# A change to a kernel

A Trainium2 kernel in Tile. Each change is traced through the code before it is run; then its result is given, and at the end why.

## The inputs

From the reference program:

~~~python
D_MODEL = 1024
BATCH = 1
SEQ = 1024
DEPTH = 1
MLA_HEADS = 8
QK_NOPE = 64
QK_ROPE = 32
V_HEAD = 64
Q_LORA = 256
KV_LORA = 128
ROPE_THETA = 10000.0
Q_BLOCK = 128
MLA_WIDTH = MLA_HEADS * V_HEAD
RWKV_HEADS = 8
RWKV_HEAD = 64
RWKV_WIDTH = RWKV_HEADS * RWKV_HEAD
DECAY_LORA = 64
A_LORA = 64
GATE_LORA = 128
GN_EPS = 64e-5
N_BRANCHES = 2
MIX_WIDTH = MLA_WIDTH + RWKV_WIDTH
FFN_HIDDEN = 2816
CONV_WIDTH = 3
NORM_EPS = 1e-6
MLA_COLS = Q_LORA + KV_LORA + QK_ROPE
RWKV_COLS = 3 * RWKV_WIDTH + A_LORA + 2 * DECAY_LORA + 2 * GATE_LORA
GATE_COLS = N_BRANCHES * D_MODEL
IN_COLS = MLA_COLS + RWKV_COLS + GATE_COLS
N_MIXERS = 4
D_FF = 4 * D_MODEL
RMS_EPS = 1e-6
CONV_KERNEL = 31
SHORT_CONV = 3
FOX_HEADS = 16
FOX_HEAD_DIM = D_MODEL // FOX_HEADS
GLA_HEADS = 4
GLA_DK = D_MODEL // 2
GLA_DV = D_MODEL
GLA_DK_HEAD = GLA_DK // GLA_HEADS
GLA_DV_HEAD = GLA_DV // GLA_HEADS
GLA_GATE_RANK = 16
GLA_TAU = 16.0
GLA_CHUNK = 64
_drawn_inputs = setup_inputs
def setup_inputs(seed=0):
    out = dict(first_inputs(seed))
    for name, value in second_inputs(seed + 1).items():
        if name != "x":
            out[name + "_2"] = value
    return out
def setup_inputs(seed=0):
    import zlib
    import numpy as np
    out = dict(_drawn_inputs(seed))
    spreads = {}
    factors = {'b_gate': 3.178,
     'q_a_norm_g': 8.0,
     'kv_a_norm_g': 8.0,
     'qn_norm_g': 8.0,
     'qr_norm_g': 8.0,
     'kn_norm_g': 8.0,
     'kr_norm_g': 8.0,
     'w2': 64.0,
     'a0': 14.144,
     'ln_x_b': 30.069,
     'ffn_conv_b': 19.98,
     'a_b_in_2': 67.212,
     'a_conv_b_2': 59.531,
     'a_ln_b_2': 86.914,
     'a_b_out_2': 60.801,
     'a2': 3.703,
     'k_k': 24.317,
     'k_a': 8.0,
     'r_k': 4.833,
     'ln_x_g': 8.0,
     'norm_ffn_g': 5.502,
     'mix_norm_2': 26.4,
     'mlp_norm_2': 3.738,
     'a_ln_g_2': 32.294}
    for name, (base, spread) in spreads.items():
        noise = np.random.default_rng([zlib.crc32(name.encode()), seed]).standard_normal(out[name].shape)
        drawn = base * np.exp(spread * noise) if base else spread * noise
        out[name] = __import__('jax').numpy.asarray(drawn.astype(out[name].dtype))
    for name, factor in factors.items():
        out[name] = (out[name] * factor).astype(out[name].dtype)
    return out
~~~

## The kernel

This version passes the check below. Parts that the changes do not touch are left out, as marked.

~~~python
import math
from itertools import zip_longest
import numpy as np
import concourse.bass as bass
import concourse.tile as tile
from concourse import mybir
F32 = mybir.dt.float32
F32R = mybir.dt.float32r
BF16 = mybir.dt.bfloat16
I32 = mybir.dt.int32
AF = mybir.ActivationFunctionType
ALU = mybir.AluOpType
AX = mybir.AxisListType
PSUM = bass.MemoryType.PSUM
DRAM = bass.MemoryType.DRAM
S = 1024
D = 1024
NF = 22
NM = 32
TAPS = 31
NAT = 2
# ... lines 22 to 27 stand in the diff
_n = 0
for _name, _w in [
    ("g_mix", 8), ("g_ffn", 8), ("g_mix2", 8), ("g_mlp", 8), ("b_gate", 16), ("q_a", 2), ("kv_a", 1),
    ("qn", 1), ("kn", 1), ("mup", 16), ("mun", 16), ("a0", 4), ("k_k", 4), ("k_a", 4), ("r_k", 4),
    ("fw", 66), ("fb", 22), ("ab_in", 16), ("cw", 248), ("cb", 8), ("al_g", 8), ("al_b", 8),
]:
    PAR[_name] = (_n, _w)
    _n += _w
NPAR = _n
CON = {"ident": 0, "trif": 128, "trib": 256, "maskf": 384, "maskb": 512, "bones": 640, "invf": 768, "rev": 784}
NCON = 912
BRO = {"qr": (0, 32), "kr": (32, 32), "lng": (64, 512), "lnb": (576, 512)}
NBRO = 1088
def bc(ap, shape):
    return ap.to_broadcast(shape)
class Builder:
    def __init__(self, tc, d):
        self.tc = tc
        self.nc = tc.nc
        self.d = d
    def pool(self, name, bufs=1, space=None):
        kw = {"name": name, "bufs": bufs, "reuse_waits": "tile"}
        if space is not None:
            kw["space"] = space
            if space == DRAM:
                kw.pop("reuse_waits")
        return self.tc.tile_pool(**kw)
    def par(self, name, i=0, p0=0, p1=128):
        o, _ = PAR[name]
        return self.par_t[p0:p1, o + i:o + i + 1]
    def con(self, name, w=128):
        o = CON[name]
        return self.con_t[:, o:o + w]
    def act(self, out, in_, func=AF.Copy, scale=1.0, bias=None, accum=None):
        kw = {}
        if bias is not None:
            kw["bias"] = bias
        if accum is not None:
            kw["accum_out"] = accum
        self.nc.scalar.activation(out=out, in_=in_, func=func, scale=scale, **kw)
    def consts(self):
        nc, d = self.nc, self.d
        cp = self.cp
        self.con_t = cp.tile([128, NCON], F32, name="con_t")
        nc.sync.dma_start(out=self.con_t, in_=d["con"])
        self.par_t = cp.tile([128, NPAR], F32, name="par_t")
        nc.sync.dma_start(out=self.par_t, in_=d["par"])
        self.eps = cp.tile([128, 2], F32, name="eps")
        nc.vector.memset(self.eps[:, 0:1], 1e-6)
        nc.vector.memset(self.eps[:, 1:2], 64e-5)
# ... lines 78 to 90 stand in the diff
        mm(ps, lh, rh, start=first, stop=False)
        mm(ps, lh, rl, start=False, stop=False)
        mm(ps, ll, rh, start=False, stop=last)
    def lin_cm(self, ps, hl, acts, half, k0=0, w0=0):
        n = len(acts)
        for k in range(n):
            a = acts[k][half]
            c = (w0 + k) * 128
            self.mm3(ps, hl[:, 0, c:c + 128], hl[:, 1, c:c + 128], a[:, 0, :], a[:, 1, :], k == 0, k == n - 1)
    def lin_tm(self, ps, hls, acts, i, c0, w):
        n = len(acts)
        half, j = divmod(i, 4)
        t = slice(j * 128, (j + 1) * 128)
        for k in range(n):
            a = acts[k][half]
# ... lines 106 to 116 stand in the diff
                                           op0=ALU.mult, op1=ALU.subtract)
    def rsqrt(self, tp, v, scale, eps, shape, tag, eng=None, op=ALU.add):
        eng = eng or self.nc.vector
        a, b, r = [tp.tile(shape, F32, name=tag + n, tag=tag + n, bufs=2) for n in "abr"]
        eng.tensor_scalar(out=a, in0=v, scalar1=scale, scalar2=eps, op0=ALU.mult, op1=op)
        i = lambda t: t.bitcast(I32)
        eng.tensor_scalar(out=i(r), in0=i(a), scalar1=-0.5, scalar2=float(0x5F375A86), op0=ALU.mult, op1=ALU.add)
        for _ in range(3):
            eng.tensor_tensor(out=b, in0=r, in1=r, op=ALU.mult)
            eng.tensor_tensor(out=b, in0=b, in1=a, op=ALU.mult)
            eng.tensor_scalar(out=b, in0=b, scalar1=-0.5, scalar2=1.5, op0=ALU.mult, op1=ALU.add)
            eng.tensor_tensor(out=r, in0=r, in1=b, op=ALU.mult)
        return r
    def norm(self, xs, gname, actp, tmp, tag="act", bufs=4):
        nc = self.nc
        acts = [[None, None] for _ in range(8)]
        for half in range(2):
            xn = []
            for j in range(4):
                x = xs(4 * half + j) if callable(xs) else xs[4 * half + j]
                junk = tmp.tile([128, 1024], BF16, name="junk", tag="junk", bufs=1)
                ss = tmp.tile([128, 1], F32, name="ss", tag="ss", bufs=4)
                self.act(junk, x, AF.Square, accum=ss)
                r = self.rsqrt(tmp, ss, 1.0 / D, 1e-6, [128, 1], "nr")
                t = tmp.tile([128, 1056], F32, name="t4", tag="t4", bufs=bufs)[:, :1024]
                nc.vector.tensor_scalar(out=t, in0=x, scalar1=r, scalar2=None, op0=ALU.mult)
                xn.append(t)
            for k in range(8):
                ps = self.ps.tile([128, 512], F32, name="ps", tag="ps")
                for j in range(4):
                    nc.tensor.transpose(ps[:, j * 128:(j + 1) * 128], xn[j][:, k * 128:(k + 1) * 128], self.ident)
                a = actp.tile([128, 2, 512], F32R, name="act", tag=tag)
                self.split(ps, a, self.par(gname, k))
                acts[k][half] = a
        return acts
    def phase_in(self):
        nc, d = self.nc, self.d
        with self.pool("inact", 16) as actp, self.pool("intmp") as tmp, \
                self.pool("inps", 4, PSUM) as self.ps, self.pool("raw", 2) as self.wraw:
            al = tmp.tile([128, 16], F32, name="al")
            self.al = al
            o, _ = PAR["mup"]
            nc.vector.tensor_tensor(out=al, in0=self.par_t[:, o:o + 16], in1=self.par_t[:, o + 16:o + 32], op=ALU.add)
            nc.vector.tensor_scalar(out=al, in0=al, scalar1=-1.0, scalar2=1.0, op0=ALU.mult, op1=ALU.add)
            self.alo = tmp.tile([128, 1024], F32, name="alo")
            with self.pool("whl", 4) as self.whl, self.pool("prep") as tp:
                self.t4 = lambda: tp.tile([128, 1056], F32, name="t4", tag="t4", bufs=6)
                big = []
                def xs(i):
                    if i % 3 == 0:
                        big.append(tp.tile([128, 3072], F32, name="xl", tag="qk", bufs=2))
# ... lines 168 to 170 left out
                self.acts = self.norm(xs, "g_mix", actp, tp, bufs=6)
                work = self.mla_work(tp)
                for _ in self.in_first(tp):
                    next(work, None)
                for _ in work:
                    pass
            with self.pool("whl", 3) as self.whl, self.pool("strm") as tp:
                self.t4 = lambda: tp.tile([128, 1056], F32, name="t4", tag="t4", bufs=9)
                self.in_streams(tp)
    def in_tile(self, m):
        nc = self.nc
        hl = self.weight(self.d["w_r"][m])
        cp = self.t4()
        nc.gpsimd.memset(cp[:, 0:1], 0.0)
        nc.gpsimd.memset(cp[:, 1025:1026], 0.0)
        for half in range(2):
            ps = self.ps.tile([128, 512], F32, name="ps", tag="ps")
            self.lin_cm(ps, hl, self.acts, half)
            self.act(cp[:, 1 + 512 * half:513 + 512 * half], ps)
        u = self.t4()[:, :1024]
        nc.vector.tensor_scalar(out=u, in0=cp[:, 1:1025], scalar1=self.al[:, m:m + 1], scalar2=None, op0=ALU.mult)
        nc.vector.scalar_tensor_tensor(out=u, in0=cp[:, 0:1024], scalar=self.par("mup", m), in1=u,
                                       op0=ALU.mult, op1=ALU.add)
        nc.vector.scalar_tensor_tensor(out=u, in0=cp[:, 2:1026], scalar=self.par("mun", m), in1=u,
                                       op0=ALU.mult, op1=ALU.add)
# ... lines 196 to 198 left out
    def in_first(self, tp):
        nc, d = self.nc, self.d
        bank = self.bank
        for dr in range(2):
# ... lines 203 to 211 left out
            for i in range(8):
                c = slice(i * 128, i * 128 + 128)
                ps = bank()
                nc.tensor.matmul(ps, u[:, c], w2, start=True, stop=True)
                sg = tp.tile([128, 512], F32, name="sg", tag="t2", bufs=4)
                self.act(sg, ps, AF.Sigmoid)
                ps = bank()
                for p in range(4):
                    nc.tensor.matmul(ps[:, p * 128:p * 128 + 128], sg[:, p * 128:p * 128 + 128], tri, start=True, stop=True)
# ... lines 221 to 224 left out
        for dr in range(2):
            u = self.in_tile(14 + dr)
            self.act(u, u, AF.Sigmoid)
# ... lines 228 to 232 left out
    def in_gate(self, m):
        hl = self.weight(self.d["w_g"][m])
        g = self.t4()[:, :1024]
        for half in range(2):
            ps = self.ps.tile([128, 512], F32, name="ps", tag="ps")
            self.lin_cm(ps, hl, self.acts, half)
            self.act(g[:, half * 512:half * 512 + 512], ps, AF.Sigmoid, bias=self.par("b_gate", m))
        self.nc.sync.dma_start(out=self.gates[m], in_=g)
    def in_streams(self, tp):
        rk = self.in_rk(0)
        m = 8
        for p in range(4):
# ... lines 245 to 252 left out
            for _ in range((1, 1, 2, 4)[p]):
# ... lines 254 to 258 left out
    def in_keys(self, tp, p, r, k):
        nc, d = self.nc, self.d
        tt, ts, stt = nc.vector.tensor_tensor, nc.vector.tensor_scalar, nc.vector.scalar_tensor_tensor
        bank = self.bank
        sel = self.con("bones")[:, 0:128:64]
        hs = lambda t, j: t[:, j * 512:j * 512 + 512]
        t4 = lambda: self.t4()[:, :1024]
        a2 = tp.tile([128, 128], F32, name="a2", tag="a2", bufs=1)
        nc.sync.dma_start(out=a2[64:128], in_=d["a2"][:, p * 128:p * 128 + 128])
        A = t4()
        for j in range(2):
            ps = bank()
            nc.tensor.matmul(ps, a2[64:128], hs(self.alo, j)[64:128], start=True, stop=True)
            self.act(hs(A, j), ps, AF.Sigmoid, bias=self.par("a0", p))
        kk = t4()
        self.act(kk, k, AF.Square, scale=self.par("k_k", p))
        ps = bank()
        for i in range(8):
            nc.tensor.matmul(ps[:, 2 * i:2 * i + 2], kk[:, i * 128:(i + 1) * 128], sel, start=True, stop=True)
        rs = self.rsqrt(tp, ps[:, 0:16], 1.0, 1e-24, [128, 16], "kr", op=ALU.max)
        for j in range(2):
            ps = bank(4, 128)
            for i in range(4):
                for h in range(2):
                    c = 8 * j + 2 * i + h
                    nc.tensor.matmul(ps[h * 64:h * 64 + 64, i], bc(rs[:, c:c + 1], [128, 64]), self.ident, start=True, stop=True)
# ... lines 285 to 287 left out
        ts(out=km, in0=A, scalar1=1.0, scalar2=self.par("k_a", p), op0=ALU.subtract, op1=ALU.mult)
        stt(out=km, in0=km, scalar=1.0, in1=k, op0=ALU.add, op1=ALU.mult)
        tt(out=A, in0=kk, in1=A, op=ALU.mult)
        rk = k
        stt(out=rk, in0=r, scalar=self.par("r_k", p), in1=km, op0=ALU.mult, op1=ALU.mult)
        ps = bank()
# ... lines 294 to 297 left out
    def in_pair(self, tp, p, r, kk, bv, km):
        nc = self.nc
        tt, stt = nc.vector.tensor_tensor, nc.vector.scalar_tensor_tensor
        pool = nc.gpsimd
        hb = lambda h: slice(h * 64, h * 64 + 64)
        for dr in range(2):
            step = -1 if dr else 1
            aa = tp.tile([128, 16, 64], F32, name="aa", tag="aa", bufs=2)
            for c0 in (0, 8):
                ch = lambda t: t[:, c0 * 64:c0 * 64 + 512].rearrange("p (c t) -> p c t", t=64)
                rows = slice(15 - c0, None if c0 else 7, -1) if dr else slice(c0, c0 + 8)
# ... lines 309 to 342 left out
    def in_value(self, p):
# ... lines 344 to 347 left out
        for dr in range(2):
            step = -1 if dr else 1
# ... lines 350 to 365 left out
    def in_inv(self, tp, p):
        nc = self.nc
        tt = nc.vector.tensor_tensor
# ... lines 369 to 371 left out
        pr = tp.tile([128, 256], F32, name="pr", tag="pr")
# ... lines 373 to 418 left out
        for half in range(2):
# ... lines 420 to 463 left out
        eng.tensor_tensor(out=t1, in0=w[0], in1=w[1], op=ALU.subtract)
        eng.tensor_tensor(out=t2, in0=w[2], in1=w[3], op=ALU.add)
# ... lines 466 to 470 left out
        eng.tensor_tensor(out=t1, in0=w[0], in1=w[1], op=ALU.subtract)
        eng.tensor_tensor(out=t2, in0=w[2], in1=w[3], op=ALU.add)
    def mla_prep(self, tp, cm, half):
        nc = self.nc
        tt = nc.vector.tensor_tensor
# ... lines 476 to 480 left out
        for j, (a, n) in enumerate(parts):
            ss = tp.tile([128, 4], F32, name="ss3", tag="ss3", bufs=2)
            for i in range(0, 4, 2):
                sq = tp.tile([128, 512], F32, name="sqq", tag="t2", bufs=4)[:, :2 * n].rearrange("p (i e) -> p i e", e=n)
                self.act(sq, cm[:, i:i + 2, a:a + n], AF.Square)
                nc.vector.tensor_reduce(out=ss[:, i:i + 2], in_=sq, axis=AX.X, op=ALU.add)
            rs = self.rsqrt(tp, ss, 1.0 / n, 1e-6, [128, 4], "cr")
            tt(out=cm[:, :, a:a + n], in0=cm[:, :, a:a + n], in1=bc(rs[:, :, None], [128, 4, n]), op=ALU.mult)
        kr = cm[:, :, 384:416]
        o, _ = BRO["kr"]
        tt(out=kr, in0=kr, in1=bc(bro[:, None, o:o + 32], [128, 4, 32]), op=ALU.mult)
        self.rope(nc.vector, kr, cos, sin, tp, 4)
        yield
        acts = []
# ... lines 495 to 507 left out
        for i in range(4):
# ... lines 509 to 521 left out
            for j, (t, a, n) in enumerate(((q, 0, 64), (q, 64, 32), (k, 0, 64))):
                sq = tp.tile([128, 512], F32, name="sqq", tag="t2", bufs=4)[:, :8 * n].rearrange("p (h e) -> p h e", e=n)
# ... lines 524 to 526 left out
        rs = self.rsqrt(tp, qss, 1.0, 1e-6, [128, 4, 8, 3], "qr")
        o, _ = BRO["qr"]
        for i in range(4):
            for j, (t, a, n) in enumerate(((q, 0, 64), (q, 64, 32), (k, 0, 64))):
                eng = nc.gpsimd if n == 32 else nc.vector
# ... lines 532 to 558 left out
    def attn_load(self, h, ap):
        nc = self.nc
        raw = lambda: ap.tile([128, 512], F32, name="lq", tag="lq", bufs=2)
# ... lines 562 to 574 left out
    def attn_sums(self, h, ap, pp):
        nc = self.nc
        tt = nc.vector.tensor_tensor
# ... lines 578 to 591 left out
        tt(out=mn, in0=nm[:, :, 0], in1=nm[:, :, 1], op=ALU.min)
        tt(out=w, in0=bc(mn[:, :, None], [128, 8, 2]), in1=nm, op=ALU.subtract)
        self.act(w, w, AF.Exp)
        tt(out=w, in0=w, in1=es, op=ALU.mult)
        sm = ap.tile([128, 8], F32, name="sm", tag="sm", bufs=2)
        tt(out=sm, in0=w[:, :, 0], in1=w[:, :, 1], op=ALU.add)
        self.act(sm, sm, AF.Ln)
        tt(out=sm, in0=mn, in1=sm, op=ALU.subtract)
        ps = pp.tile([128, 512], F32, name="as", tag="as", bufs=NAS)
# ... lines 601 to 603 left out
        tt(out=ls[:, 1], in0=ps[0:8, 0:128], in1=ls[:, 0].bitcast(F32), op=ALU.subtract)
        for j in range(2):
            nc.sync.dma_start(out=qT[96:97, j, :].bitcast(F32), in_=ls[:, j].bitcast(F32))
    def attn_out(self, h, v, ap, pp):
        nc = self.nc
        tt = nc.vector.tensor_tensor
        qT, kT = self.qk[h % 2]
        for half in range(2):
            c = slice(half * 512, half * 512 + 512)
            acc = pp.tile([128, 512], F32, name="acc", tag="acc", bufs=1)
# ... lines 614 to 655 left out
    def rw_prep(self, g, rp, tp):
        nc = self.nc
        tt = nc.vector.tensor_tensor
        hb = lambda h: slice(h * 64, h * 64 + 64)
        bank = lambda *s: self.rpp.tile([128] + list(s), F32, name="sm", tag="sm", bufs=NSM)
        T = lambda n: rp.tile([128, 2, 2, 4, 64], F32, name=n, tag=n, bufs=2)
        def load(t, src, q=slice(None)):
# ... lines 663 to 692 left out
    def rw_scan(self, g, tp, Z, lh, ab, bkt, tb):
        nc = self.nc
        pp = self.rpp
        tt = nc.vector.tensor_tensor
# ... lines 697 to 705 left out
        for i in range(2):
# ... lines 707 to 721 left out
            if g < 7 or i == 0:
# ... lines 723 to 725 left out
                tt(out=zt, in0=px, in1=zs, op=ALU.add)
                pb = bc(self.pe[:, :, 2 * g + i, :, None], [128, 2, 4, 64])
                if i == 0:
                    for h in range(2):
                        (tt if h else pool.tensor_tensor)(out=Z[h][hb(h), 1], in0=zt[hb(h)], in1=pb[hb(h)], op=ALU.mult)
# ... lines 731 to 737 left out
    def rw_out(self, od, tiles, g, tp, bank):
        nc = self.nc
        tt = nc.vector.tensor_tensor
        pool = nc.gpsimd
        sm = tp.tile([128, 2, 8], F32, name="gs", tag="gs", bufs=2)
        va = tp.tile([128, 2, 8], F32, name="va", tag="va", bufs=2)
        for dr in range(2):
            nc.vector.tensor_reduce(out=sm[:, dr], in_=od[dr], axis=AX.X, op=ALU.add)
            pool.tensor_scalar(out=sm[:, dr], in0=sm[:, dr], scalar1=1.0 / 64, scalar2=None, op0=ALU.mult)
            tt(out=od[dr], in0=od[dr], in1=bc(sm[:, dr, :, None], [128, 8, 64]), op=ALU.subtract)
            s2 = tp.tile([128, 8, 64], F32, name="s2", tag="s2")
            self.act(s2, od[dr], AF.Square)
            nc.vector.tensor_reduce(out=va[:, dr], in_=s2, axis=AX.X, op=ALU.add)
        rs = self.rsqrt(tp, va, 1.0 / 64, 64e-5, [128, 2, 8], "gr", pool)
        for dr in range(2):
            rows = slice(tiles[dr] * 128, tiles[dr] * 128 + 128)
            tt(out=od[dr], in0=od[dr], in1=bc(rs[:, dr, :, None], [128, 8, 64]), op=ALU.mult)
            y = od[dr].rearrange("p h e -> p (h e)")
            o, _ = BRO["lng"]
            tt(out=y, in0=y, in1=self.bro[:, o:o + 512], op=ALU.mult)
            vn = tp.tile([128, 8, 64], F32, name="vn", tag="vn")
            nc.sync.dma_start(out=vn.rearrange("p h e -> p (h e)"), in_=self.vt[rows, :])
            pool.tensor_tensor(out=vn, in0=vn, in1=bc(self.bon[:, tiles[dr], :, None], [128, 8, 64]), op=ALU.mult)
            o, _ = BRO["lnb"]
            tt(out=y, in0=y, in1=self.bro[:, o:o + 512], op=ALU.add)
            tt(out=od[dr], in0=od[dr], in1=vn, op=ALU.add)
            gl = tp.tile([128, 128], F32, name="gl", tag="gl")
            nc.sync.dma_start(out=gl, in_=self.dglo[dr][:, rows])
            pg = bank(512)
            nc.tensor.matmul(pg, gl, self.g2[:, dr], start=True, stop=True)
            tt(out=y, in0=y, in1=pg, op=ALU.mult)
            if g < 4:
                nc.sync.dma_start(out=self.obt[rows, :], in_=y)
                continue
            ot = tp.tile([128, 512], F32, name="ot", tag="vn")
            nc.sync.dma_start(out=ot, in_=self.obt[rows, :])
            pool.tensor_tensor(out=y, in0=y, in1=ot, op=ALU.add)
            po = bank(4, 128)
            for p in range(4):
                nc.tensor.transpose(po[:, p], y[:, p * 128:p * 128 + 128], self.ident)
            ob = tp.tile([128, 4, 128], F32, name="obs", tag="s2")
            self.act(ob, po)
            nc.sync.dma_start(out=self.obb[:, rows].rearrange("(q p) t -> p q t", p=128), in_=ob)
    def phase_mix(self):
        nc, d = self.nc, self.d
        tt = nc.vector.tensor_tensor
        with self.pool("xact", 1) as actp, self.pool("xtmp") as tmp, self.pool("raw", 4) as self.wraw, \
                self.pool("whl", 5) as self.whl, self.pool("xps", 8, PSUM) as pp:
            self.ps = pp
            for i in range(8):
                nc.sync.dma_start(out=self.R[i], in_=d["x"][i * 128:(i + 1) * 128, :])
            for half in range(2):
                hc = slice(half * 512, half * 512 + 512)
                oa = []
                for k in range(8):
                    src = self.oab if k < 4 else self.obb
                    t = tmp.tile([128, 512], F32, name="o", tag="o", bufs=3)
                    nc.sync.dma_start(out=t, in_=src[(k % 4) * 128:(k % 4) * 128 + 128, hc])
                    a = actp.tile([128, 2, 512], F32R, name="oact", tag="oact", bufs=12)
                    self.split(t, a)
                    oa.append([a, a])
                gm = []
                for m in range(8):
                    hl = self.weight(d["w_o"][m])
                    y = []
                    for b in range(2):
                        g = tmp.tile([128, 512], F32, name="gt", tag="gt", bufs=4)
                        nc.sync.dma_start(out=g, in_=self.gates[b * 8 + m][:, hc])
                        ps = pp.tile([128, 512], F32, name="ps", tag="ps")
                        self.lin_cm(ps, hl, oa[4 * b:4 * b + 4], 0, w0=4 * b)
                        tt(out=g, in0=ps, in1=g, op=ALU.mult)
                        y.append(g)
                    nc.gpsimd.tensor_tensor(out=y[0], in0=y[0], in1=y[1], op=ALU.add)
                    a = actp.tile([128, 2, 512], F32R, name="gact", tag="gact", bufs=10)
                    self.split(y[0], a)
                    gm.append(a)
                self.rows_k_outer(gm, d["w_merge"], half)
    def rows_k_outer(self, acts, w, half):
        nc = self.nc
        ps = [[self.ps.tile([128, 512], F32, name="ps", tag="ps") for _ in range(2)] for _ in range(4)]
        for k in range(8):
            hl = self.weight(w[k])
            a = acts[k]
            for i in range(4):
                t = slice(i * 128, i * 128 + 128)
                for n in range(2):
                    c = slice(n * 512, n * 512 + 512)
                    self.mm3(ps[i][n], a[:, 0, t], a[:, 1, t], hl[:, 0, c], hl[:, 1, c], k == 0, k == 7)
        for i in range(4):
            r = self.R[4 * half + i]
            for n in range(2):
                c = slice(n * 512, n * 512 + 512)
                nc.vector.tensor_tensor(out=r[:, c], in0=ps[i][n], in1=r[:, c], op=ALU.add)
    def down(self, hid, ws, last=False):
        nc = self.nc
        for i in range(8):
            for n in range(2):
                ps = self.ps.tile([128, 512], F32, name="ps", tag="ps")
                self.lin_tm(ps, [(w, 0) for w in ws], hid, i, n * 512, 512)
                r = self.R[i][:, n * 512:n * 512 + 512]
                nc.vector.tensor_tensor(out=r, in0=ps, in1=r, op=ALU.add)
            if last:
                nc.sync.dma_start(out=self.d["out"][i * 128:(i + 1) * 128, :], in_=self.R[i])
    def phase_ffn(self):
        nc, d = self.nc, self.d
        tt, ts, stt = nc.vector.tensor_tensor, nc.vector.tensor_scalar, nc.vector.scalar_tensor_tensor
        BL = 3
        with self.pool("fact", 1) as actp, self.pool("ftmp") as tmp, self.pool("raw", 3) as self.wraw, \
                self.pool("whl", 5) as self.whl, self.pool("fps", 8, PSUM) as self.ps:
            acts = self.norm(self.R, "g_ffn", _Tag(actp, 22), tmp)
            for j0 in range(0, NF, BL):
                hid, ws = [], []
                for j in range(j0, min(NF, j0 + BL)):
                    wg = self.weight(d["w_gate"][j])
                    cp = tmp.tile([128, 1056], F32, name="t4", tag="t4", bufs=4)
                    nc.gpsimd.memset(cp[:, 0:1], 0.0)
                    nc.gpsimd.memset(cp[:, 1025:1026], 0.0)
                    for half in range(2):
                        ps = self.ps.tile([128, 512], F32, name="ps", tag="ps")
                        self.lin_cm(ps, wg, acts, half)
                        self.act(cp[:, 1 + 512 * half:513 + 512 * half], ps)
                    t = tmp.tile([128, 1056], F32, name="t4", tag="t4", bufs=4)[:, :1024]
                    w = lambda i: self.par("fw", i * NF + j)
                    ts(out=t, in0=cp[:, 1:1025], scalar1=w(1), scalar2=self.par("fb", j), op0=ALU.mult, op1=ALU.add)
                    stt(out=t, in0=cp[:, 0:1024], scalar=w(0), in1=t, op0=ALU.mult, op1=ALU.add)
                    stt(out=t, in0=cp[:, 2:1026], scalar=w(2), in1=t, op0=ALU.mult, op1=ALU.add)
                    self.act(t, t, AF.Silu)
                    wu = self.weight(d["w_up"][j])
                    hh = []
                    for half in range(2):
                        c = slice(half * 512, half * 512 + 512)
                        ps = self.ps.tile([128, 512], F32, name="ps", tag="ps")
                        self.lin_cm(ps, wu, acts, half)
                        tt(out=t[:, c], in0=ps, in1=t[:, c], op=ALU.mult)
                        a = actp.tile([128, 2, 512], F32R, name="act", tag="act", bufs=22)
                        self.split(t[:, c], a)
                        hh.append(a)
                    hid.append(hh)
                for j in range(j0, min(NF, j0 + BL)):
                    ws.append(self.weight(d["w_down"][j]))
# ... lines 878 to 951 stand in the diff
        BL = 3
        with self.pool("gact", 1) as actp, self.pool("gtmp") as tmp, self.pool("raw", 3) as self.wraw, \
                self.pool("whl", 5) as self.whl, self.pool("gps", 8, PSUM) as self.ps:
            acts = self.norm(self.R, "g_mlp", _Tag(actp, 22), tmp)
            for j0 in range(0, NM, BL):
                hid, ws = [], []
                js = range(j0, min(NM, j0 + BL))
                for j in js:
                    w = self.weight(d["w1"][j])
                    hh = []
                    for half in range(2):
                        ps = self.ps.tile([128, 512], F32, name="ps", tag="ps")
                        self.lin_cm(ps, w, acts, half)
                        t = tmp.tile([128, 512], F32, name="t", tag="t", bufs=3)
                        self.act(t, ps, AF.Relu)
                        stt(out=t, in0=ps, scalar=0.0, in1=t, op0=ALU.max, op1=ALU.mult)
                        a = actp.tile([128, 2, 512], F32R, name="act", tag="act", bufs=22)
                        self.split(t, a)
                        hh.append(a)
                    hid.append(hh)
                for j in js:
                    ws.append(self.weight(d["w2m"][j]))
                self.down(hid, ws, j0 + BL >= NM)
class _Tag:
    def __init__(self, pool, bufs):
        self.pool, self.bufs = pool, bufs
    def tile(self, shape, dtype, name, tag):
        return self.pool.tile(shape, dtype, name=name, tag=tag, bufs=self.bufs)
INS = ["x", "onez", "pos", "par", "bro", "con", "w_mla", "w_r", "w_g", "w_uq", "w_ukv", "w2", "a2", "g2", "w_o", "w_merge",
       "w_gate", "w_up", "w_down", "a_in", "a_out", "a_bo", "w1", "w2m"]
def body(tc, d):
    b = Builder(tc, d)
    with b.pool("cp") as b.cp, b.pool("dr", 1, DRAM) as dp:
# ... lines 985 to 1001 left out
        with b.pool("early") as ep:
            b.bro = ep.tile([128, NBRO], F32, name="bro")
            tc.nc.sync.dma_start(out=b.bro, in_=d["bro"].to_broadcast([128, NBRO]))
# ... lines 1005 to 1008 left out
        with b.pool("res") as res:
            b.R = [res.tile([128, 1024], F32, name=f"R{i}") for i in range(8)]
# ... lines 1011 to 1014 left out
def layout(inp):
    f = lambda n: np.asarray(inp[n])
    L = lambda n: f(n)[0]
    def cm(w):
        k, m = w.shape
        return np.ascontiguousarray(w.reshape(k // 128, 128, m // 128, 128).transpose(2, 1, 0, 3).reshape(m // 128, 128, k))
    def rows(w):
        return np.ascontiguousarray(w.reshape(w.shape[0] // 128, 128, w.shape[1]))
    def cols(v):
        return np.ascontiguousarray(v.reshape(-1, 128).T)
    z = np.float32(0)
    w = L("w_in")
    w_mla, w_rw, w_g = w[:, :416], w[:, 416:2400], w[:, 2400:]
    def rw_order(t):
        pad = np.zeros(t.shape[:-1] + (64,), np.float32)
        c = lambda a, b: t[..., a:b]
        return np.concatenate([c(0, 1536), c(1600, 1664), c(1536, 1600), c(1664, 1728), pad, c(1728, 1984)], axis=-1)
    par = {n: None for n in PAR}
    for n, src in (("g_mix", "norm_mix_g"), ("g_ffn", "norm_ffn_g"), ("g_mix2", "mix_norm_2"), ("g_mlp", "mlp_norm_2"),
                   ("b_gate", "b_gate"), ("q_a", "q_a_norm_g"), ("kv_a", "kv_a_norm_g"), ("a0", "a0"), ("k_k", "k_k"),
                   ("k_a", "k_a"), ("r_k", "r_k"), ("fb", "ffn_conv_b"), ("ab_in", "a_b_in_2"), ("cb", "a_conv_b_2"),
                   ("al_g", "a_ln_g_2"), ("al_b", "a_ln_b_2")):
        par[n] = cols(L(src))
    one = np.ones(64, np.float32)
    for n, src in (("qn", "qn_norm_g"), ("kn", "kn_norm_g")):
        par[n] = np.concatenate([L(src), one])[:, None]
    mu = rw_order(L("shift_mu"))
    par["mup"], par["mun"] = cols(mu[0]), cols(mu[1])
    par["fw"] = np.concatenate([cols(t) for t in L("ffn_conv_w")], axis=1)
    par["cw"] = np.concatenate([cols(t) for t in L("a_conv_w_2")], axis=1)
    par_a = np.ascontiguousarray(np.concatenate([par[n] for n in PAR], axis=1))
    bro = np.concatenate([L("qr_norm_g"), L("kr_norm_g"), L("ln_x_g"), L("ln_x_b")])[None, :]
    i = np.arange(128)
# ... lines 1048 to 1050 left out
    con = np.zeros((128, NCON), np.float32)
    con[:, 0:128] = np.eye(128)
    con[:, 128:256] = np.where(c64 & (s <= t), -EM05, 0.0)
    con[:, 256:384] = np.where(c64 & (s >= t), -EM05, 0.0)
    con[:, 384:512] = np.where(a_cols, s < t, s <= t)
    con[:, 512:640] = np.where(a_cols, s < t, s <= 63 - t)
    con[:, 640:768] = c64
    con[:, 784:912] = c64 & (s + t == 63)
    con[:, 768:784] = (np.float32(10000.0) ** (-np.arange(0, 32, 2, dtype=np.float32) / np.float32(32))).astype(np.float32)
    return {
        "x": np.ascontiguousarray(f("x")[0]),
        "pos": np.ascontiguousarray(f("positions")[0].reshape(8, 128).T),
        "par": par_a,
        "onez": np.concatenate([np.ones((1, 1024), np.float32), np.zeros((63, 1024), np.float32)]),
        "bro": np.ascontiguousarray(bro),
        "con": con,
        "w_mla": np.ascontiguousarray(w_mla.reshape(4, 2, 128, 416).transpose(0, 2, 1, 3).reshape(4, 128, 832)),
        "w_r": cm(rw_order(w_rw)),
        "w_g": cm(w_g),
        "w_uq": rows(L("w_uq")),
        "w_ukv": np.ascontiguousarray(L("w_ukv").reshape(128, 8, 2, 64).transpose(0, 2, 1, 3).reshape(128, 1024)),
        "w2": np.ascontiguousarray(np.concatenate([L("w2"), L("w0")[:, None, :], np.zeros((2, 63, 512), np.float32)], axis=1)),
        "a2": np.ascontiguousarray(L("a2")),
        "g2": np.ascontiguousarray(L("g2")),
        "w_o": cm(L("w_o")),
        "w_merge": rows(L("w_merge")),
        "w_gate": cm(L("w_ffn_gate")),
        "w_up": cm(L("w_ffn_up")),
        "w_down": rows(L("w_ffn_down")),
        "a_in": cm(L("a_w_in_2")),
        "a_out": rows(L("a_w_out_2")),
        "a_bo": np.ascontiguousarray(f("a_b_out_2")),
        "w1": cm(L("mlp_w1_2")),
        "w2m": rows(L("mlp_w2_2")),
    }
def kernel(**inputs):
# ... lines 1087 to 1096 left out
    d["out"] = nc.dram_tensor("out_0", (S, D), F32, kind="ExternalOutput").ap()
# ... lines 1098 to 1100 left out
    return np.asarray(r.results[0]["out_0"]).reshape(1, S, D)
~~~

## The check

Each version is built for the chip and then run in the instruction-level simulator with its race detector on. The run must end, and the outputs must be finite and agree with the reference within bounds. A version can fail by a data race, a semaphore race, a deadlock, NaN or inf, wrong values, a read of memory that it has not written, or a refusal by the build. The simulator fills memory that was never written with NaN and refuses most reads of bytes that still belong to an earlier tile. Tile gives a tile its slot at its first write; tiles of one tag take their slots in the order in which the code first writes them, while other ready work may be reordered; a deadlock over slots is found when the kernel is built.

## Change 1, to the kernel above

~~~diff
--- before.py
+++ after.py
@@ -22,6 +22,8 @@
 NSM = 1
 NAS = 2
 NAP = 1
+NCS = 24
+CONV = [(12, 0)] * 6 + [(10, 8)] * 2
 SCALE = 1.0 / math.sqrt(96.0)
 EM05 = math.exp(-0.5)
 PAR = {}
@@ -78,13 +80,17 @@
         self.ident = self.con("ident")
         self.ones = cp.tile([128, 128], F32, name="ones")
         nc.vector.memset(self.ones, 1.0 / D)
-    def weight(self, src, w=1024):
+    def low(self, out, src, hi, pool=False):
+        nc = self.nc
+        eng = nc.gpsimd if pool else nc.vector
+        eng.tensor_tensor(out=out, in0=src, in1=hi.bitcast(F32), op=ALU.subtract)
+    def weight(self, src, w=1024, pool=False):
         nc = self.nc
         raw = self.wraw.tile([128, 1024], F32, name="raw", tag="raw")
         nc.sync.dma_start(out=raw[:, :w], in_=src)
         hl = self.whl.tile([128, 2, 1024], F32R, name="whl", tag="whl")
         self.act(hl[:, 0, :w], raw[:, :w])
-        nc.vector.tensor_tensor(out=hl[:, 1, :w], in0=raw[:, :w], in1=hl[:, 0, :w].bitcast(F32), op=ALU.subtract)
+        self.low(hl[:, 1, :w], raw[:, :w], hl[:, 0, :w], pool)
         return hl
     def mm3(self, ps, lh, ll, rh, rl, first, last):
         mm = self.nc.tensor.matmul
@@ -106,11 +112,11 @@
             hl, o = hls[k]
             self.mm3(ps, a[:, 0, t], a[:, 1, t], hl[:, 0, o + c0:o + c0 + w], hl[:, 1, o + c0:o + c0 + w],
                      k == 0, k == n - 1)
-    def split(self, src, act, g=None):
+    def split(self, src, act, g=None, pool=False):
         nc = self.nc
         if g is None:
             self.act(act[:, 0, :], src)
-            nc.vector.tensor_tensor(out=act[:, 1, :], in0=src, in1=act[:, 0, :].bitcast(F32), op=ALU.subtract)
+            self.low(act[:, 1, :], src, act[:, 0, :], pool)
         else:
             self.act(act[:, 0, :], src, scale=g)
             nc.vector.scalar_tensor_tensor(out=act[:, 1, :], in0=src, scalar=g, in1=act[:, 0, :].bitcast(F32),
@@ -878,74 +884,165 @@
                 self.down(hid, ws)
     def phase_conf(self):
         nc, d = self.nc, self.d
-        tt, ts, stt = nc.vector.tensor_tensor, nc.vector.tensor_scalar, nc.vector.scalar_tensor_tensor
-        ones = self.ones
+        tt, stt = nc.vector.tensor_tensor, nc.vector.scalar_tensor_tensor
         P = TAPS - 1
-        with self.pool("cact", 1) as actp, self.pool("ctmp") as tmp, self.pool("raw", 3) as self.wraw, \
-                self.pool("whl", 4) as self.whl, self.pool("cps", 8, PSUM) as self.ps:
-            acts = self.norm(self.R, "g_mix2", _Tag(actp, 16), tmp)
-            bo = tmp.tile([128, 1056], F32, name="t4", tag="t4", bufs=4)[:, :1024]
-            nc.sync.dma_start(out=bo, in_=d["a_bo"].to_broadcast([128, 1024]))
-            for i in range(8):
-                nc.gpsimd.tensor_tensor(out=self.R[i], in0=self.R[i], in1=bo, op=ALU.add)
+        with self.pool("cact", 1) as actp, self.pool("raw", 2) as self.wraw, self.pool("ctmp", 1) as tmp, \
+                self.pool("cps", 2, PSUM) as self.ps, self.pool("cpm", 1, PSUM) as pa:
+            slot = lambda: actp.tile([128, 2, 544], F32R, name="act", tag="act", bufs=NCS)
             cv = [tmp.tile([128, 1024], F32, name=f"cv{j}") for j in range(8)]
-            sm = tmp.tile([128, 1024], F32, name="smc")
-            for j in range(8):
-                wa = self.weight(d["a_in"][j])
-                wg = self.weight(d["a_in"][8 + j])
-                hp = tmp.tile([128, 1056], F32, name="t4", tag="t4", bufs=4)
+            small = lambda: tmp.tile([128, 512], F32, name="sg", tag="sg", bufs=2)
+            pm = pa.tile([128, 1024], F32, name="pm")
+            wide = lambda: pa.tile([128, 1024], F32, name="acc", tag="acc", bufs=2)
+            o, n = PAR["cw"]
+            cw = tmp.tile([128, 2, n], F32R, name="cw")
+            self.split(self.par_t[:, o:o + n], cw)
+            def weight(src, pool=False):
+                raw = self.wraw.tile([128, 1024], F32, name="raw", tag="raw")
+                nc.sync.dma_start(out=raw, in_=src)
+                out = []
+                for o in (0, 512):
+                    hl = slot()
+                    self.act(hl[:, 0, :512], raw[:, o:o + 512])
+                    self.low(hl[:, 1, :512], raw[:, o:o + 512], hl[:, 0, :512], pool)
+                    out.append(hl)
+                return out
+            def rows():
+                acts = [[None, None] for _ in range(8)]
+                for half in range(2):
+                    for j in range(4):
+                        x, t = self.R[4 * half + j], cv[4 * half + j]
+                        ss = tmp.tile([128, 1], F32, name="ss", tag="ss", bufs=4)
+                        self.act(t, x, AF.Square, accum=ss)
+                        r = self.rsqrt(tmp, ss, 1.0 / D, 1e-6, [128, 1], "nr")
+                        nc.vector.tensor_scalar(out=t, in0=x, scalar1=r, scalar2=None, op0=ALU.mult)
+                    for k in range(8):
+                        ps = self.ps.tile([128, 512], F32, name="ps", tag="ps")
+                        for j in range(4):
+                            nc.tensor.transpose(ps[:, j * 128:(j + 1) * 128],
+                                                cv[4 * half + j][:, k * 128:(k + 1) * 128], self.ident)
+                        a = acts[k][half] = slot()
+                        self.split(ps, a[:, :, :512], self.par("g_mix2", k))
+                return acts
+            def gated(j, ww):
+                hp = tmp.tile([128, 1056], F32, name="hp", tag="hp", bufs=3)
                 nc.gpsimd.memset(hp[:, 0:P], 0.0)
-                for half in range(2):
-                    c = slice(half * 512, half * 512 + 512)
-                    pg = self.ps.tile([128, 512], F32, name="ps", tag="ps")
-                    self.lin_cm(pg, wg, acts, half)
-                    g = tmp.tile([128, 512], F32, name="sg", tag="sg", bufs=2)
-                    self.act(g, pg, AF.Sigmoid, bias=self.par("ab_in", 8 + j))
-                    pa = self.ps.tile([128, 512], F32, name="ps", tag="ps")
-                    self.lin_cm(pa, wa, acts, half)
-                    stt(out=hp[:, P + half * 512:P + half * 512 + 512], in0=pa, scalar=self.par("ab_in", j), in1=g,
-                        op0=ALU.add, op1=ALU.mult)
-                for half in range(2):
-                    o = half * 512
-                    t = cv[j][:, o:o + 512]
-                    ts(out=t, in0=hp[:, o:o + 512], scalar1=self.par("cw", j), scalar2=self.par("cb", j),
-                       op0=ALU.mult, op1=ALU.add)
-                    for k in range(1, TAPS):
-                        stt(out=t, in0=hp[:, o + k:o + k + 512], scalar=self.par("cw", k * 8 + j), in1=t,
-                            op0=ALU.mult, op1=ALU.add)
-                    if j:
-                        nc.gpsimd.tensor_tensor(out=sm[:, o:o + 512], in0=t,
-                                                in1=sm[:, o:o + 512] if j > 1 else cv[0][:, o:o + 512], op=ALU.add)
-            for half in range(2):
+                gs = []
+                for b in (1, 0):
+                    w = ww[1 - b] if ww else weight(d["a_in"][8 * b + j])
+                    for half in range(2):
+                        ps = self.ps.tile([128, 512], F32, name="ps", tag="ps")
+                        for k in range(8):
+                            c = slice(k % 4 * 128, k % 4 * 128 + 128)
+                            h, a = w[k // 4], acts[k][half]
+                            self.mm3(ps, h[:, 0, c], h[:, 1, c], a[:, 0, :512], a[:, 1, :512], k == 0, k == 7)
+                        if b:
+                            g = small()
+                            self.act(g, ps, AF.Sigmoid, bias=self.par("ab_in", 8 + j))
+                            gs.append(g)
+                        else:
+                            o = P + half * 512
+                            stt(out=hp[:, o:o + 512], in0=ps, scalar=self.par("ab_in", j), in1=gs[half],
+                                op0=ALU.add, op1=ALU.mult)
+                return hp
+            def by_pe(j, hp, acc):
+                k0, n = CONV[j]
+                dg = []
+                for k in range(n):
+                    if k % 4 == 0:
+                        dg.append(slot())
+                    for b in range(2):
+                        i = (k0 + k) * 8 + j
+                        self.act(dg[-1][:, b, k % 4 * 128:k % 4 * 128 + 128], self.ident,
+                                 scale=cw[:, b, i:i + 1].bitcast(F32))
+                for h in range(0, 1024, 512):
+                    hs = slot()
+                    self.split(hp[:, h + k0:h + k0 + 511 + n], hs[:, :, :511 + n])
+                    for k in range(n):
+                        g, w = dg[k // 4], slice(k % 4 * 128, k % 4 * 128 + 128)
+                        self.mm3(acc[:, h:h + 512], g[:, 0, w], g[:, 1, w], hs[:, 0, k:k + 512], hs[:, 1, k:k + 512],
+                                 k == 0, k == n - 1)
+            def conv(j, hp, acc, o, step):
+                c = slice(o, o + step)
+                x = lambda k: hp[:, o + k:o + k + step]
+                w = lambda k: self.par("cw", k * 8 + j)
+                t, a = cv[j][:, c], acc[:, c]
+                np, ne = CONV[j]
+                for k in range(np):
+                    if k == 0:
+                        self.act(t, x(0), AF.Identity, scale=w(0), bias=self.par("cb", j))
+                    else:
+                        p = tmp.tile([128, 1024], F32, name="tap", tag="tap", bufs=2)[:, :step]
+                        self.act(p, x(k), scale=w(k))
+                        nc.gpsimd.tensor_tensor(out=t, in0=p, in1=t, op=ALU.add)
+                for k in range(np + ne, TAPS):
+                    if k == np:
+                        nc.vector.tensor_scalar(out=a, in0=x(k), scalar1=w(k), scalar2=None, op0=ALU.mult)
+                    else:
+                        stt(out=a, in0=x(k), scalar=w(k), in1=a, op0=ALU.mult, op1=ALU.add)
+                tt(out=t, in0=a, in1=t, op=ALU.add)
+                for h in range(o, o + step, 512):
+                    s = slice(h, h + 512)
+                    nc.tensor.matmul(pm[:, s], self.ones, cv[j][:, s], start=j == 0, stop=j == 7)
+            def normed(half):
                 c = slice(half * 512, half * 512 + 512)
-                pm = self.ps.tile([128, 512], F32, name="ps", tag="ps")
-                nc.tensor.matmul(pm, ones, sm[:, c], start=True, stop=True)
-                ss = tmp.tile([128, 512], F32, name="ssc", tag="ssc", bufs=1)
+                z = wide()
                 for j in range(8):
                     t = cv[j][:, c]
-                    tt(out=t, in0=t, in1=pm, op=ALU.subtract)
-                    q = tmp.tile([128, 512], F32, name="sq", tag="sg", bufs=2)
-                    if j == 0:
-                        self.act(ss, t, AF.Square)
-                    else:
-                        self.act(q, t, AF.Square)
-                        nc.gpsimd.tensor_tensor(out=ss, in0=ss, in1=q, op=ALU.add)
+                    tt(out=t, in0=t, in1=pm[:, c], op=ALU.subtract)
+                    q = small()
+                    self.act(q, t, AF.Square)
+                    nc.tensor.matmul(z[:, :512], self.ones, q, start=j == 0, stop=j == 7)
+                v = small()
+                self.act(v, z[:, :512])
                 pv = self.ps.tile([128, 512], F32, name="ps", tag="ps")
                 for i in range(4):
-                    nc.tensor.matmul(pv[:, i:i + 1], ss[:, i * 128:(i + 1) * 128], ones[:, 0:1], start=True, stop=True)
+                    nc.tensor.matmul(pv[:, i:i + 1], v[:, i * 128:(i + 1) * 128], self.ident[:, 0:1], start=True, stop=True)
                 rs = self.rsqrt(tmp, pv[:, 0:4], 1.0, 1e-6, [128, 4], "lr")
-                pr = self.ps.tile([128, 512], F32, name="ps", tag="ps")
                 for i in range(4):
-                    nc.tensor.transpose(pr[:, i * 128:(i + 1) * 128], bc(rs[:, i:i + 1], [128, 128]), self.ident)
+                    nc.tensor.transpose(z[:, 512 + i * 128:512 + (i + 1) * 128], bc(rs[:, i:i + 1], [128, 128]), self.ident)
                 la = []
                 for j in range(8):
                     t = cv[j][:, c]
-                    tt(out=t, in0=t, in1=pr, op=ALU.mult)
+                    tt(out=t, in0=t, in1=z[:, 512:], op=ALU.mult)
                     self.act(t, t, AF.Silu, scale=self.par("al_g", j), bias=self.par("al_b", j))
-                    a = actp.tile([128, 2, 512], F32R, name="act", tag="act", bufs=16)
-                    self.split(t, a)
+                    a = slot()
+                    self.split(t, a[:, :, :512], pool=True)
                     la.append(a)
-                self.rows_k_outer(la, d["a_out"], half)
+                return la
+            def out(half, la):
+                for i in range(4):
+                    t = slice(i * 128, i * 128 + 128)
+                    for n in range(2):
+                        ps = self.ps.tile([128, 512], F32, name="ps", tag="ps")
+                        for k in range(8):
+                            a, w = la[k], ws[k][n]
+                            self.mm3(ps, a[:, 0, t], a[:, 1, t], w[:, 0, :512], w[:, 1, :512], k == 0, k == 7)
+                        r = self.R[4 * half + i][:, n * 512:n * 512 + 512]
+                        tt(out=r, in0=ps, in1=r, op=ALU.add)
+            ww = [weight(d["a_in"][8]), weight(d["a_in"][0])]
+            acts = rows()
+            prev = gated(0, ww)
+            for j in range(7):
+                nxt = gated(j + 1, None)
+                acc = wide()
+                if CONV[j][1]:
+                    by_pe(j, prev, acc)
+                conv(j, prev, acc, 0, 1024)
+                prev = nxt
+            bo = tmp.tile([128, 1024], F32, name="tap", tag="tap", bufs=2)
+            nc.sync.dma_start(out=bo, in_=d["a_bo"].to_broadcast([128, 1024]))
+            acc = wide()
+            if CONV[7][1]:
+                by_pe(7, prev, acc)
+            conv(7, prev, acc, 0, 512)
+            ws = [weight(d["a_out"][k], True) for k in range(8)]
+            la = normed(0)
+            conv(7, prev, acc, 512, 512)
+            for i in range(8):
+                nc.gpsimd.tensor_tensor(out=self.R[i], in0=self.R[i], in1=bo, op=ALU.add)
+            out(0, la)
+            la = normed(1)
+            out(1, la)
     def phase_mlp(self):
         nc, d = self.nc, self.d
         stt = nc.vector.scalar_tensor_tensor
~~~

### Trace

1. Hunks, in order.
- Constants: NCS=24 and CONV (taps 0–11 to ScalarE and GpSimd for j=0..5; for j=6,7 ten there and eight to PE).
- `low`: the subtraction goes to VectorE or GpSimd. `weight` and `split` take `pool`, default False.
- `phase_conf`: pools cact (tag act, 24 slots of [128,2,544]), raw 2, ctmp, PSUM cps (ps, 2) and cpm (pm, acc×2). New local `weight`, `rows`, `gated`, `by_pe`, `conv`, `normed`, `out`.

2. `low` and its callers. With pool False the instruction equals the removed one. Pool is True only in `weight(d["a_out"][k], True)`, whose source is `raw`, and in `split(t, a[:, :, :512], pool=True)`, whose source is `cv`. Could GpSimd meet PSUM, which the Trainium skill's PSUM page forbids? Both sources and both destinations are SBUF. The splits that read PSUM (`ps` in `rows`) go through the `g` branch on VectorE. Closed.

3. PSUM banks. ps takes 2×1, pm [128,1024] F32 is 4096 bytes, so 2, and acc takes 2×2. The sum is 8 of 8. Every matmul names 512 columns or fewer starting at 0 or 512, so none crosses a bank.

4. SBUF, in bytes per partition. act 24×4352=104448; cv 32768; hp 3×4224=12672; sg 4096; tap 8192; cw 1984; raw 8192. These make 172352. Around them R is 32768, con 3648, par 477×4 padded to 1920, ones 512, eps 32; small tags ss 128, nr 192, lr 192. Total 211744 against about 212,800. Are there unseen cp tiles? The removed version held act 16×4096=65536, t4 16896, cv 32768, smc 4096, sg 4096, ssc 2048, raw 12288, whl 32768, junk 2048: 172544, with the same surroundings and small tags. The new phase is 192 bytes smaller, so whatever stands in the omitted lines, it fits where the old one did.

5. Act slots, by count. `ww` takes 4, `rows` takes 16: 20 live. gated(0) reads `ww`. gated(1) loads a_in[9] into slots 21–22 and a_in[1] into 23–24. gated(2) needs four more: `ww` was freed by gated(0)'s matmuls, which need nothing later. Does the long life of `acts` block rotation? Slots come from a free pool; phase_ffn likewise keeps 16 live among 22 with hid tiles turning over. At j=6 gated(7) ends the life of `acts`, then by_pe(6) takes 2 dg and 2 hs. by_pe(7) takes four more. Then `ws` takes 16 and la(0) takes 8: exactly 24. All earlier users have finished by instructions written before. la(1) needs 8, freed by out(0)'s matmuls, written before normed(1). No act slot is asked for whose release lies behind the asker.

6. The tap tag has two slots and `bo` sits in one from before conv(7) until the R additions, which follow conv(7,...,512,512). Does p starve? conv(7) allocates nine p tiles per half, each freed by its GpSimd addition, so the second slot serves them all in turn. Slower, but no cycle.

7. Other tags. sg: gated writes two g, both consumed by the stt of b=0, whose matmuls need only ps, weights and `acts`; the next gated waits for that. normed uses q in turn, each freed by its matmul, then v. hp: prev, nxt and one spare. acc: acc(7) lives across normed(0), whose z takes acc(6)'s slot; z of normed(1) takes whichever is free, acc(7) having ended with conv(7,512). ps: each is drained by ScalarE or VectorE before the third is needed.

8. Is everything read also written? hp: columns 0–29 memset, 30–1053 by stt. conv's largest read is 30+1024=1054, exclusive. by_pe at h=512 reads 522..1041, exclusive; 519 columns go to hs of width 544. The last shifted read is 7+512=519. dg: n=8 gives two slots with columns 0..511 written for both b. Weight halves write 512 columns and only those are read.

9. Do the taps add up? j=0: ScalarE k=0 with bias, k=1..11 through GpSimd, then VectorE range(12,31), with k==12 starting `a` through tensor_scalar. j=6: k=0..9, PE 10..17, VectorE range(18,31); k==np never occurs, so acc holds PE's sum, started by `k == 0` in each bank. Bank 0 and bank 1 groups are separate. The closing `tt(out=t, in0=a, in1=t)` has one PSUM input. The stt has hp from SBUF and acc from PSUM, also one, as the PSUM page requires; writes are 4-byte.

10. Diagonal product: lhsT is ident scaled per partition by hi or lo of cw, so the output row m is w[m]·hs[m]. The hi of cw is already F32R-rounded, so the copy keeps it. Operand shape [128,1] with bitcast F32 is a legal scale, and `split` writes cw before any use.

11. pm: matmul for j with start=j==0, stop=j==7 in both banks. Between these, other matmuls' start flags hit other banks only, so the bits survive. conv(7,0) closes bank 0; normed(0) reads pm[:, 0:512] while bank 1 is still open, and its final matmul comes in conv(7,512). ones is 1/D, so pm is the mean and z[:, :512] the variance, equal in all rows. `v` against ident[:,0:1] picks row 0, giving pv[m,i]; rsqrt with scale 1.0 and 1e-6 matches the old one. Transposes go to z's second bank, read from there by VectorE.

12. cv as scratch in `rows`: Square output, then normalised rows, then transposes. conv's first write of cv[j] follows those reads, and Tile orders that overlap. normed(0) alters columns 0–511 after pm's matmuls read them; conv(7,512) writes only columns 512 up.

13. Indices: gated b=1 uses ww[0]=a_in[8], the gate; b=0 uses ww[1]=a_in[0]. Later trips load 8+j, then j. k//4 and k%4 match the 512-column cut. ws[k][n] holds the rows of a_out for n. R receives bo on GpSimd before out(0), and out's `tt` adds to it. Norm's R reads come first.

14. Names: `np` in conv is local; `out` inside weight is local; `acts` and `ws` are bound before the calls that close over them. The Trainium skill does not say how GpSimd rounds an F32R output; `low` declares the F32R tile as output either way.

15. Weighing: no fault has followed from the printed lines. The riskiest new access is the 24-slot act tag, full when ws and la(0) are live; `out(0, la)` before `la = normed(1)` closes it. Second is `bo` in tap. Space is no tighter than before. The forecast is a pass, with the remaining doubt on slot scheduling.

Verdict before the run: it passes the check (chance of passing: 82 in 100).

### Result

The version passed the check.

## Why change 1 passed

A near version deadlocked:

~~~text
DeadlockException: Deadlock detected!
Tile act_19159 (needed by I-19160, InstActivation from kernel.py::69) is waiting for a slot of tag 'act' (without tag= or offset=, a tile's tag is its name) of pool 'cact' (bufs=24); all of that tag's slots are held by act_18912, act_18921, act_19004, act_19007, act_19012, act_19015, act_19020, act_19023, act_19028, act_19031, act_19036, act_19039, act_19044, act_19047, act_19052, act_19055, act_19060, act_19063, act_19129, act_19134, act_19139, act_19144, act_19149, act_19154.
If the tiles on a line above must be live at the same time, raise bufs= for their tag or give some of them another tag.
[cut]
~~~

From that version to this one:

~~~diff
--- before.py
+++ after.py
@@ -945,27 +945,21 @@
                                 op0=ALU.add, op1=ALU.mult)
                 return hp
-            diag = {}
-            def by_pe(j, hp, o, step, k0, n):
-                if j not in diag:
-                    diag[j] = []
-                    for k in range(n):
-                        if k % 4 == 0:
-                            diag[j].append(slot())
-                        for b in range(2):
-                            i = (k0 + k) * 8 + j
-                            self.act(diag[j][-1][:, b, k % 4 * 128:k % 4 * 128 + 128], self.ident,
-                                     scale=cw[:, b, i:i + 1].bitcast(F32))
-                out = []
-                for h in range(o, o + step, 512):
+            def by_pe(j, hp, acc):
+                k0, n = CONV[j]
+                dg = []
+                for k in range(n):
+                    if k % 4 == 0:
+                        dg.append(slot())
+                    for b in range(2):
+                        i = (k0 + k) * 8 + j
+                        self.act(dg[-1][:, b, k % 4 * 128:k % 4 * 128 + 128], self.ident,
+                                 scale=cw[:, b, i:i + 1].bitcast(F32))
+                for h in range(0, 1024, 512):
                     hs = slot()
                     self.split(hp[:, h + k0:h + k0 + 511 + n], hs[:, :, :511 + n])
-                    ps = self.ps.tile([128, 512], F32, name="ps", tag="ps")
                     for k in range(n):
-                        dg = diag[j][k // 4]
-                        w = slice(k % 4 * 128, k % 4 * 128 + 128)
-                        self.mm3(ps, dg[:, 0, w], dg[:, 1, w], hs[:, 0, k:k + 512], hs[:, 1, k:k + 512],
+                        g, w = dg[k // 4], slice(k % 4 * 128, k % 4 * 128 + 128)
+                        self.mm3(acc[:, h:h + 512], g[:, 0, w], g[:, 1, w], hs[:, 0, k:k + 512], hs[:, 1, k:k + 512],
                                  k == 0, k == n - 1)
-                    out.append(ps)
-                return out
             def conv(j, hp, acc, o, step):
                 c = slice(o, o + step)
@@ -974,22 +968,19 @@
                 t, a = cv[j][:, c], acc[:, c]
                 np, ne = CONV[j]
-                pe = by_pe(j, hp, o, step, np, ne) if ne else []
                 for k in range(np):
                     if k == 0:
-                        self.act(t, x(0), scale=w(0))
+                        self.act(t, x(0), AF.Identity, scale=w(0), bias=self.par("cb", j))
                     else:
                         p = tmp.tile([128, 1024], F32, name="tap", tag="tap", bufs=2)[:, :step]
                         self.act(p, x(k), scale=w(k))
                         nc.gpsimd.tensor_tensor(out=t, in0=p, in1=t, op=ALU.add)
-                k = np + ne
-                nc.vector.tensor_scalar(out=a, in0=x(k), scalar1=w(k), scalar2=self.par("cb", j),
-                                        op0=ALU.mult, op1=ALU.add)
-                for k in range(np + ne + 1, TAPS):
-                    stt(out=a, in0=x(k), scalar=w(k), in1=a, op0=ALU.mult, op1=ALU.add)
+                for k in range(np + ne, TAPS):
+                    if k == np:
+                        nc.vector.tensor_scalar(out=a, in0=x(k), scalar1=w(k), scalar2=None, op0=ALU.mult)
+                    else:
+                        stt(out=a, in0=x(k), scalar=w(k), in1=a, op0=ALU.mult, op1=ALU.add)
                 tt(out=t, in0=a, in1=t, op=ALU.add)
                 for h in range(o, o + step, 512):
                     s = slice(h, h + 512)
-                    if ne:
-                        tt(out=cv[j][:, s], in0=pe[(h - o) // 512], in1=cv[j][:, s], op=ALU.add)
                     nc.tensor.matmul(pm[:, s], self.ones, cv[j][:, s], start=j == 0, stop=j == 7)
             def normed(half):
@@ -1034,9 +1025,14 @@
             for j in range(7):
                 nxt = gated(j + 1, None)
-                conv(j, prev, wide(), 0, 1024)
+                acc = wide()
+                if CONV[j][1]:
+                    by_pe(j, prev, acc)
+                conv(j, prev, acc, 0, 1024)
                 prev = nxt
             bo = tmp.tile([128, 1024], F32, name="tap", tag="tap", bufs=2)
             nc.sync.dma_start(out=bo, in_=d["a_bo"].to_broadcast([128, 1024]))
             acc = wide()
+            if CONV[7][1]:
+                by_pe(7, prev, acc)
             conv(7, prev, acc, 0, 512)
             ws = [weight(d["a_out"][k], True) for k in range(8)]
~~~

The risky place is tag `act`, with NCS = 24 slots. `ws = [weight(d["a_out"][k], True) for k in range(8)]` takes 16 and `normed(0)` takes 8 more before `out(0, la)` frees any, so nothing else may still hold a slot.

The deciding rule comes from the builder's message and the stated check: a tile waits for a free slot of its tag, and a cycle over slots is refused at build. Here `by_pe(7, prev, acc)` writes both halves' matmuls before `ws`. Its diagonals and shifted copies are then released by instructions already written, leaving 16 + 8 = 24.

The near version called `by_pe` inside `conv` and kept the diagonals in `diag`. Column tile 7's second half, `conv(7, prev, acc, 512, 512)`, comes after `normed(0)` and still reads `diag[7]`. The message fits: its 24 holders group as act_18912 and act_18921 (likely the two diagonal tiles), sixteen from act_19004 to act_19063 (likely `ws`) and six from act_19129 to act_19154 (likely `la`). The seventh `la` tile, act_19159, waits. The diagonals are released only by the second half's matmuls, which also read a shifted copy `hs` of the same tag, first written after all of `la`; and `la` is released only by the matmuls of `out(0, la)`, which read all eight. Moving the second half's product into `acc` ahead of `ws` removes that hold.

On a chip. No chip run of this version is shown, and a pass in the simulator leaves that open.

The trace in hindsight. The forecast was right. Step 5 decided it: "exactly 24", with "All earlier users have finished by instructions written before". That is the condition the near version breaks, though the step does not spell out that `by_pe(7)` must cover both halves before `ws`.

Step 3 has one false clause: not every TensorE write starts "at 0 or 512". The transposes into `ps` and `z` start at multiples of 128, and the matmuls into `pv[:, i:i + 1]` start at columns 0 to 3. Each still stays inside one bank, so its conclusion holds. The byte sums 172352, 172544 and 211744, the 8 banks, the nine `p` tiles, and the bounds 1054, 1041 and 519 all recount as written.

Step 4 covers left-out tiles by comparison with the removed phase. Step 14 leaves GpSimd's F32R rounding open; the pass shows only that it does no harm to the check in the simulator. The pass also settles the build's doubts over slots and space.

To carry over. When work is split into halves around a phase that fills a tag, count the slots at that peak, including any cached tile that the later half still reads; if they exceed the tag's slots and that later read also needs a new tile of the same tag, first written after the peak, write the cached tile's last reader before the peak, raise `bufs=` or give some of the tiles another tag.
